# A change to a kernel

A Trainium2 kernel in raw Bass. Each change is traced through the code before it is run; then its result is given, and at the end why.

## The inputs

From the reference program:

~~~python
D_MODEL = 1024
BATCH = 1
SEQ = 512
DEPTH = 1
CHUNK = 64
N_META = 16
Q_BLOCK = 128
EPS = 1e-6
NEG_INF = -1e30
ROPE_BASE = 10000.0
FOX_HEADS = 8
FOX_HEAD_DIM = D_MODEL // (2 * FOX_HEADS)
FOX_WIDTH = FOX_HEADS * FOX_HEAD_DIM
MLA_HEADS = 8
MLA_NOPE_DIM = 64
MLA_ROPE_DIM = 32
MLA_V_DIM = D_MODEL // (2 * MLA_HEADS)
MLA_Q_RANK = D_MODEL // 4
MLA_KV_RANK = D_MODEL // 8
MLA_QK_DIM = MLA_NOPE_DIM + MLA_ROPE_DIM
MLA_WIDTH = MLA_HEADS * MLA_V_DIM
D_MIX = FOX_WIDTH + MLA_WIDTH
IN_SPLITS = (FOX_WIDTH, FOX_WIDTH, FOX_WIDTH, FOX_HEADS, FOX_WIDTH,
             MLA_Q_RANK, MLA_KV_RANK, MLA_ROPE_DIM, MLA_WIDTH)
D_IN = sum(IN_SPLITS)
CTX_LEN = 256
GRID_W = 64
D_MIX_2 = D_MODEL
HEAD_DIM = 64
ATT_HEADS = 8
ATT_KV_HEADS = 2
GQA_GROUP = ATT_HEADS // ATT_KV_HEADS
D_ATT = ATT_HEADS * HEAD_DIM
D_ATT_KV = ATT_KV_HEADS * HEAD_DIM
ATT_SCALE = HEAD_DIM ** -0.5
ROPE_THETA = 10000.0
ROPE_PAIRS = HEAD_DIM // 4
RWKV_HEADS = 8
RWKV_HEAD = 64
D_DECAY_LORA = 64
def setup_inputs(seed=0):
    out = dict(first_inputs(seed))
    for name, value in second_inputs(seed + 1).items():
        if name != "x":
            out[name + "_2"] = value
    return out
def setup_inputs(seed=0):
    import zlib
    import numpy as np
    out = dict(_drawn_inputs(seed))
    spreads = {}
    factors = {'q_norm': 4.3,
     'kv_norm': 2.828,
     'ctx_2': 4.161,
     'c_ctx_2': 3.316,
     'b_ada_2': 7.604,
     'q_gain_2': 8.0,
     'k_gain_2': 8.0,
     'decay_up_2': 8.0,
     'iclr_a0_2': 5.594,
     'iclr_up_2': 3.306,
     'k_k_2': 3.521,
     'k_a_2': 3.224,
     'lnx_g_2': 8.0,
     'lnx_b_2': 54.134,
     'ln1_b_2': 2.947,
     'ln2_b_2': 2.918}
    for name, (base, spread) in spreads.items():
        noise = np.random.default_rng([zlib.crc32(name.encode()), seed]).standard_normal(out[name].shape)
        drawn = base * np.exp(spread * noise) if base else spread * noise
        out[name] = __import__('jax').numpy.asarray(drawn.astype(out[name].dtype))
    for name, factor in factors.items():
        out[name] = (out[name] * factor).astype(out[name].dtype)
    return out
~~~

## The kernel

This version passes the check below. Parts that the changes do not touch are left out, as marked.

~~~python
from contextlib import ExitStack
import concourse.bass as bass
from concourse import mybir
F32 = mybir.dt.float32
ALU = mybir.AluOpType
ACT = mybir.ActivationFunctionType
AX = mybir.AxisListType.X
P = 128
D = 1024
KT = D // P
SEQ, META, CTX = 512, 16, 256
QT = SEQ // P
# ... lines 13 to 20 left out
BANK = 512
# ... lines 22 to 25 left out
NEG = -1e30
CONST = {}
_at = 0
for _name, _w in (("ident", 128), ("causal", 128), ("mcos", 80), ("msin", 80),
                  ("qcos", 64), ("qsin", 64), ("acos", 128), ("asin", 128),
                  ("ident2", 64), ("headsum", 32),
                  ("headspread", 512), ("slot", 64), ("blockones", 128), ("groupsum", 2)):
    CONST[_name] = (_at, _w)
    _at += _w
# ... lines 35 to 41 stand in the diff
VEC = {}
_at = 0
for _name, _w in (("norm_pre", 8), ("q_norm", 2), ("kv_norm", 1), ("b_f", 1), ("cvec", 16), ("b_ada", 48),
                  ("mu", 14), ("w0", 8), ("a0", 8), ("k_k", 4), ("k_a", 4), ("r_k", 4), ("lnx_g", 4), ("lnx_b", 4)):
    VEC[_name] = (_at, _w)
    _at += _w
# ... lines 48 to 54 stand in the diff
    ("xT", KT * 528, LOAD, PROJ1),
    ("fqT", 8 * SEQ, PROJ1, FOX), ("fkT", 8 * 528, PROJ1, FOX), ("fv", 5 * 512, PROJ1, FOX),
    ("cum", 528, PROJ1, FOX), ("fox_cum", 528, PROJ1, PROJ1), ("fgate", 4 * 512, PROJ1, FOX), ("mgate", 4 * 512, PROJ1, MLA),
    ("cqkv", 5 * 424, PROJ1, PROJ1), ("mixT", 8 * SEQ, FOX, MOD),
    ("prob", 4 * 640, PROJ1, FOX), ("probT", 4 * 640, FOX, FOX), ("mprob", 4 * 640, MLAPREP, MLA),
    ("mprobT", 4 * 640, MLA, MLA), ("gprob", 4 * 768, GQA, GQA), ("gprobT", 4 * 768, GQA, GQA), ("scaled", 256, FOX, MLA), ("factor", 256, FOX, GQA),
    ("qrot", 3 * 512, PROJ2, QTURN),
    ("cqT", 2 * 528, PROJ1, MLAPREP), ("ckvT", 528, PROJ1, MLAPREP), ("krT", 528, PROJ1, MLAPREP),
    ("qrow", 4 * 768, MLAPREP, MLAPREP), ("rtmp", 2 * 512, MLAPREP, MLAPREP), ("krow", 5 * 32, PROJ1, PROJ1), ("ktmp", 256, PROJ1, PROJ1),
# ... lines 64 to 77 left out
    ("yacc", 4 * 512, RWKV, RWPOST), ("scan", N_SCAN * 512, RWKV, RWPOST), ("rwT", 4 * 512, RWPOST, ROUTE),
# ... lines 79 to 89 left out
def place():
    def order(t):
        return t[0] != "xring", t[0] not in ("const", "vec", "small", "mod"), first.index(t[0]) if t[0] in first else 99, -(t[3] - t[2]), -t[1]
# ... lines 93 to 110 left out
    raise AssertionError(("no place for", high))
JOBS = []
_ada = 0
for _name, _n, _engines in (("cqkv", 4, "d"), ("cmeta", 1, "d"), ("fv", 4, "da"), ("fmeta", 1, "d"), ("flog", 1, "d"),
                            ("fgate", 4, "a"), ("cq", 2, "d"), ("ckv", 1, "d"), ("kr", 1, "d"), ("fq", 4, "da"), ("fk", 4, "da"), ("mgate", 4, "a")):
    for _i in range(_n):
        JOBS.append((PROJ1, _name, _i, _engines[_i % len(_engines)]))
# ... lines 118 to 125 left out
for _ph, _name, _i, _ in JOBS:
    if _name == "ada" or (_name not in ("adac", "cmeta", "fmeta", "flog", "cq", "ckv", "kr") and _i == 0):
        PROJ1_UNITS.append((_name, _i))
# ... lines 129 to 150 left out
def unit_list(w):
    def cols(m, lo, n):
        return (m[:, lo:lo + n].rearrange("(k p) n -> p k n", p=P), m.shape[0] // P, n)
    def rows(m, half):
        return m.rearrange("(p k) n -> p k n", k=KT)[:, 4 * half:4 * half + 4, :], 4, D
# ... lines 156 to 159 left out
    for name, i in PROJ1_UNITS:
        src, k, n = cols(w["w_ada_2"][0], i * 512, 512) if name == "ada" else cols(w_in, *part[name])
        units.append((src, k, n + 8 if name == "cqkv" else n))
# ... lines 163 to 172 left out
STAGES = {
    "dve_stage": (
# ... lines 175 to 177 left out
        "o_var ").split(),
    "act_stage": (
# ... lines 180 to 182 left out
        "o_ss o_std ").split(),
    "pe_stage": (
        "gt1_rep gt2_rep aff_turned rank_turned ").split(),
# ... lines 186 to 190 left out
def program(nc, w, out):
    at, top = place()
    with ExitStack() as ctx:
        arena = ctx.enter_context(nc.sbuf_tensor("arena", [P, top], F32))
        ring = ctx.enter_context(nc.sbuf_tensor("ring", [P, RING, SLOT], F32))
        PS = ctx.enter_context(nc.psum_tensor("PS", [P, 8 * BANK], F32))
        x1_dram = nc.dram_tensor("x1_scratch", (P, 4 * D), F32, kind="Internal").ap()
        sems = {}
        def sem(name):
            if name not in sems:
                sems[name] = ctx.enter_context(nc.semaphore(name))
            return sems[name]
        def stage(name):
            return sem(next(k for k, v in STAGES.items() if name in v))
        def after(name):
            return stage(name), next(v.index(name) + 1 for v in STAGES.values() if name in v)
        def T(name, lo=0, n=None, p=(0, P)):
            off, size = at[name]
            assert lo + (size - lo if n is None else n) <= size, name
            return arena[p[0]:p[1], off + lo:off + (size if n is None else lo + n)]
        def C(name, lo=0, n=None, p=(0, P)):
# ... lines 212 to 223 left out
        def bank(b, lo=0, n=BANK, p=(0, P)):
            return PS[p[0]:p[1], b * BANK + lo:b * BANK + lo + n]
# ... lines 226 to 289 left out
        def _(sp):
            sp.dma_start(C("ident"), w["consts"][:, 0:P]).then_inc(sem("ident_loaded"), 16)
# ... lines 292 to 296 left out
            for i, (src, k, n) in enumerate(units[:U_EXP]):
# ... lines 298 to 304 left out
                sp.dma_start(unit(i)[:, :, 0:416] if i == UNIT_OF["cqkv"] else unit(i), src).then_inc(loaded(i)[0], 16)
            for x, (src, _, _) in enumerate(units[U_EXP:]):
# ... lines 307 to 313 left out
                sp.dma_start(unit(U_EXP + x), src).then_inc(loaded(U_EXP + x)[0], 16)
        NMEANS = {"o": 0}
        def stats_act(act, link, tag, srcs, mean, junk):
            for i, (src, n) in enumerate(srcs):
                if mean:
                    act.wait_ge(sem("nmean_ready"), NMEANS[tag] + i + 1)
                link(act.activation(T(junk, 0, D, (0, n)), src, ACT.Square,
# ... lines 321 to 326 left out
        def tile_stats(dve, link, src, i, name):
            dve.bn_stats(bn_parts[:, 0, :], src[:, 0:512])
            link(dve.bn_stats(bn_parts[:, 1, :], src[:, 512:1024]))
# ... lines 330 to 339 left out
        def row_mean(dve, link, tag, i, src):
            link(dve.tensor_reduce(st_sum[:, i:i + 1], src, AX, ALU.add))
# ... lines 342 to 375 left out
        def att_scores(kind, qt, r):
            lo = 2 * r * BANK + (128 if kind == "gqa" else 248 if qt == 3 else 0)
            return PS[:, lo:lo + att_width(kind, qt)]
        def tails(G):
            return sum(1 for g in range(G + 1) if g >= 2 * PAIRS or g % PAIRS >= 12)
        def att_pe(pe, kind):
            for i in range(PAIRS + 2):
                if i < PAIRS:
                    G, qt, j = BASE[kind] + i, i // 4, i % 4
                    q0 = qt * P
                    for r in range(2):
# ... lines 387 to 390 left out
                        if kind == "gqa":
                            for half in range(2):
                                rows = (half * 64, half * 64 + 64)
                                mm = pe.matmul(s[:, half * 384:half * 384 + 384], gqT[rows[0]:rows[1], h, q0:q0 + P],
                                               gkD[rows[0]:rows[1], h // 4, :], start=True, stop=True)
                        else:
# ... lines 397 to 401 left out
                            if kind == "fox":
                                mm = pe.matmul(s[:, n - P:n], C("ident"), C("causal"), start=False, stop=True)
                        mm.then_inc(sem("scores_ready"), 1)
                if 1 <= i < PAIRS + 1:
                    G, qt = BASE[kind] + i - 1, (i - 1) // 4
                    nk = att_chunks(kind, qt)
                    for r in range(2):
# ... lines 409 to 413 left out
                        for c in range(nk):
                            to = bank(4 + r, c * P, P) if c < 4 else bank(6, r * 256 + (c - 4) * P, P)
                            mm = pe.transpose(to, probs[kind][:, G % 2, r, c * P:c * P + P], C("ident"))
                        mm.then_inc(sem("probs_turned"), 1)
                if i >= 2:
# ... lines 419 to 437 left out
                    for r in range(2):
# ... lines 439 to 441 left out
                        mm = pe.matmul(bank(7, P, P, (64 * r, 64 * r + 64)), lhs, C("ident"), start=True, stop=True)
                    mm.then_inc(sem("pair_done"), 1)
        def att_act(act, kind):
            for i in range(PAIRS + 3):
                if i >= 3:
# ... lines 447 to 450 left out
                    act.activation(factor[:, G % 2, :], bank(7, P, P), ACT.Copy).then_inc(sem("factor_out"), 1)
# ... lines 452 to 461 left out
                if 1 <= i < PAIRS + 1:
# ... lines 463 to 467 left out
                    if nk > 4:
                        n = (nk - 4) * P
                        act.activation(probTs[kind][:, G % 2, :, 512:512 + n],
                                       bank(6).rearrange("p (r n) -> p r n", r=2)[:, :, 0:n], ACT.Copy)\
                            .then_inc(sem("tails_out"), 1)
                    else:
                        act.activation(probTs[kind][:, G % 2, 1, 0:nk * P], bank(5, 0, nk * P), ACT.Copy)\
# ... lines 475 to 515 left out
        def job_matmuls(pe, name, i, s):
            A, B = 2 * s, 2 * s + 1
# ... lines 518 to 523 left out
            elif name == "fk":
                u = unit(UNIT_OF[name])
                for b, t0 in ((A, 0), (B, 264)):
# ... lines 527 to 536 left out
            elif name in ("cq", "ckv"):
                pe.wait_ge(*after("cq_scaled"))
                f = 256 if name == "ckv" else i * P
                for t in range(5):
                    n = META if t == 4 else P
                    mm = pe.transpose(bank(A + t // 4, t % 4 * P, n), cqkv[0:n, t, f:f + P], ident[0:n, 0:n])
            elif name == "kr":
                krow = T("krow").rearrange("p (t n) -> p t n", n=32)
                for t in range(5):
                    n = META if t == 4 else P
                    mm = pe.transpose(bank(A + t // 4, t % 4 * P, n, (0, 32)), krow[0:n, t, :], ident[0:n, 0:n])
            elif name == "flog":
                pe.wait_ge(sem("slot_dve"), emptied([n for n, j in enumerate(JOBS) if j[1] == "fmeta"][0])[1])
                for t in range(4):
                    pe.transpose(bank(A, t * P, P, (0, 8)), cqkv[:, t, 416:424], ident)
                mm = pe.transpose(bank(B, 0, META, (0, 8)), cqkv[0:META, 4, 416:424], ident[0:META, 0:META])
# ... lines 553 to 567 left out
            elif name == "adac":
# ... lines 569 to 578 left out
                for m in range(4):
                    mm = pe.transpose(bank(A, m * P, P), row[:, m * P:m * P + P], ident)
            elif name == "mq":
                u = unit(U_UP)
                for b, lo, n in ((A, 0, 512), (B, 512, 256)):
# ... lines 584 to 590 left out
            elif name == "mk":
                u = unit(U_UP + 1)[:, 0, i * 128:i * 128 + 64]
                for b in (A, B):
                    mm = pe.matmul(bank(b, 0, 264, (0, 64)), u, T("ckvT", (b - A) * 264, 264), start=True, stop=True)
            elif name == "kksum":
                pe.wait_ge(sem("kksq_ready"), 4)
                for b, t0, n in ((A, 0, 512), (B, 512, 256)):
# ... lines 598 to 608 left out
            else:
                u = unit(U_IN2 + 2 + i // 4)
                for b, t0, n in ((A, CTX, SEQ), (B, 0, CTX)):
                    if (i < 4 or i == 13) and b == B:
# ... lines 613 to 620 left out
        def jobs_pe(pe, phase, before=None):
# ... lines 622 to 642 left out
        def job_empty(e, is_act, name, i, s):
            A, B = 2 * s, 2 * s + 1
            rows = META if i == 4 else P
            def copy(dst, src):
                return e.activation(dst, src, ACT.Copy) if is_act else e.tensor_copy(dst, src)
            if name == "fq":
                for q in range(2):
                    src = bank(A, 0, 512, (q * 64, q * 64 + 64))
                    to = fqT[0:64, 2 * i + q, :]
                    ins = e.activation(to, src, ACT.Copy, scale=FOX_SCALE) if is_act else \
                        e.tensor_scalar(to, src, FOX_SCALE, None, ALU.mult)
                return ins
            if name == "fk":
                for q in range(2):
                    half = (q * 64, q * 64 + 64)
                    copy(fkT[0:64, 2 * i + q, 0:264], bank(A, 0, 264, half))
                    ins = copy(fkT[0:64, 2 * i + q, 264:528], bank(B, 0, 264, half))
# ... lines 660 to 672 left out
            if name == "adac" and i in PERM:
                half, c = (i % 2 * 64, i % 2 * 64 + 64), i // 2 * 8
                return e.tensor_tensor(mod[half[0]:half[1], c:c + 8, :],
                                       bank(A, 0, 16, half).rearrange("p (c v) -> p c v", v=2),
                                       bc(T("vec", VEC["b_ada"][0] + c, 8, half), 2), ALU.add)
# ... lines 678 to 690 left out
            if name in ("cq", "ckv"):
# ... lines 692 to 694 left out
                return e.tensor_scalar(to[:, 512:528], bank(B, 0, META), gain, None, ALU.mult)
            if name == "kr":
                copy(T("krT", 0, 512, (0, 32)), bank(A, 0, 512, (0, 32)))
                return copy(T("krT", 512, META, (0, 32)), bank(B, 0, META, (0, 32)))
            if name == "flog":
                copy(T("cum", 0, 512, (0, 8)), bank(A, 0, 512, (0, 8)))
                return copy(T("cum", 512, META, (0, 8)), bank(B, 0, META, (0, 8)))
            if name == "mq":
                return copy(qrow[:, i, :], PS[:, A * BANK:A * BANK + 768])
# ... lines 704 to 707 left out
            if name == "mk":
                copy(mkT[0:64, i, 0:264], bank(A, 0, 264, (0, 64)))
                return copy(mkT[0:64, i, 264:528], bank(B, 0, 264, (0, 64)))
            if name == "kksum":
                return e.activation(kkn[0:8, :], PS[0:8, A * BANK:A * BANK + TOK2], ACT.Sqrt)
# ... lines 713 to 719 left out
            if not (i < 4 or i == 13):
                copy(raw[:, i % 2, 1:257], bank(B, 0, 256))
            return copy(raw[:, i % 2, 259:771], bank(A))
        def jobs_empty(e, which, phase, after=None):
# ... lines 724 to 736 left out
        ident = C("ident")
# ... lines 738 to 750 left out
        h2T = T("h2T").rearrange("p (b k t) -> p b k t", b=2, k=KT)
        router = T("router").rearrange("p (k e) -> p k e", e=EXP)
        aff = T("aff").rearrange("p (t e) -> p t e", e=EXP)
        pos = T("pos").rearrange("p (t e) -> p t e", e=EXP)
        hot = T("hot").rearrange("p (b t c) -> p b t c", b=2, t=4)
        hotg = T("hotg").rearrange("p (t c) -> p t c", t=4)
        hotT = T("hotT").rearrange("p (b t) -> p b t", b=2)
        xinT = T("xinT").rearrange("p (b k c) -> p b k c", b=2, k=KT)
        kkT = T("kkT").rearrange("p (j t) -> p j t", t=TOK2)
# ... lines 760 to 773 stand in the diff
            return PS[:, 2 * b * BANK:(2 * b + 2) * BANK].rearrange("p (d n) -> p d n", d=2)[:, :, half * 256:
                                                                                            half * 256 + 256]
        def pair4(b, half=0):
            return PS[:, 2 * b * BANK:(2 * b + 2) * BANK].rearrange("p (d s n) -> p d s n", d=2, n=64)[
                :, :, half * 4:half * 4 + 4, :]
        def pair_wide(b, part):
            return PS[:, 2 * b * BANK:(2 * b + 2) * BANK].rearrange("p (d s n) -> p d s n", d=2, n=128)[
                :, :, :, part * 64:part * 64 + 64]
        def both(name):
            return W[name].rearrange("p (d m) -> p d m", d=2)
        def both4(name):
            return W[name].rearrange("p (d j n) -> p d j n", d=2, n=64)
        def masks(name, i=0):
            return C(name, i * 256, 256).rearrange("p (s n) -> p s n", n=64).unsqueeze(1).broadcast_to([P, 2, 4, 64])
# ... lines 788 to 807 left out
        def rk_prod(j):
            return T("scan", (4 + j) * 512, 512)
        def kk_sq_all(n):
            return T("scan", 0, n)
        def rwkv_pe(pe):
            pe.wait_ge(sem("lora_loaded"), 48)
            A, B = "parity of the head", "parity of the pair"
# ... lines 815 to 817 left out
            def heads(frm, to):
                for j2 in range(2):
                    for r, c, d in CORNERS:
# ... lines 821 to 824 left out
                        yield 2 * j2 + jj, q, d
            def whole(x, where):
                def block(d, j, q):
                    i, o = half_other(where, j, q)
                    s = 4 * d + j // 2 * 2 + o
                    return x[i * 64:i * 64 + 64, s * 64:s * 64 + 64]
                return block
            def split(x, where, width=64, part=0):
                def block(d, j, q):
                    i, o = half_other(where, j, q)
                    lo = (4 * o + 2 * d + j // 2) * width + part * 64
                    return x[i * 64:i * 64 + 64, lo:lo + 64]
                return block
            def al_of(g):
# ... lines 839 to 846 stand in the diff
                    i, o = half_other(to, j, q)
                    at, s = (d, j // 2 * 2 + o) if by_direction else (o, 2 * d + j // 2)
                    lo = pcol(b, at, half) + s * 64
                    mm = pe.matmul(PS[i * 64:i * 64 + 64, lo:lo + 64], lhs(d, j, q), rhs(d, j, q),
                                   start=clear == "each" or clear == "bank" and (at, i) not in begun,
                                   stop=True, skip_group_check=(clear != "each"))
                    begun.add((at, i))
                return mm
            def turned(b, half, src):
                for d in range(2):
                    for j2 in range(2):
                        lo = pcol(b, d, half) + j2 * P
                        mm = pe.matmul(PS[:, lo:lo + P], src(d, j2), ident, is_transpose=True, start=(j2 == 0), stop=True,
                                       skip_group_check=True)
                return mm
            def opened(b, half, x):
                for q in range(2):
                    lo = pcol(b, q, half)
                    mm = pe.matmul(PS[:, lo:lo + 256], ident, x.rearrange("p (s q n) -> p q s n", q=2, n=64)[:, q],
                                   start=True, stop=True, skip_group_check=True)
                return mm
            def pairs_of(x):
                return lambda d, j2: x[:, d * 256 + j2 * P:d * 256 + j2 * P + P]
            def values_of(g):
                return lambda d, j2: T("vT", step_tok(g, d) * 4 + j2 * P, P)
            def two_products(b, lhs, g):
                n = 2 if g >= 4 else 1
                for j, q, d in heads(A, B):
                    i, o = half_other(B, j, q)
                    lo = (2 * b + o) * BANK + (2 * d + j // 2) * 128
                    mm = pe.matmul(PS[i * 64:i * 64 + 64, lo:lo + 64 * n], whole(W[lhs], A)(d, j, q),
# ... lines 878 to 890 left out
            def row_op(a):
                return whole(T("scan", SCAN.index("bkN") * 512 + a * 512, 512), B)
            for g in range(12):
                lat = g >= 4
# ... lines 895 to 897 left out
                turned(2, 1, values_of(g))
                product(2, 0, A, B, al_of(g), whole(W["bt"], A)).then_inc(sem("an_done"), 1)
                pe.wait_ge(sem("z_in"), g + 1)
                if g > 4:
                    pe.wait_ge(sem("y_added"), 2 * (g - 4))
                turned(3, 0, pairs_of(W["bt"]))
                turned(3, 1, pairs_of(W["kd"])).then_inc(sem("rows_done"), 1)
                if g:
                    pe.wait_ge(sem("s_summed"), g)
                two_products(1, "kd", g).then_inc(sem("ak_done"), 1)
                pe.wait_ge(sem("x0_ready"), g + 1)
# ... lines 909 to 918 stand in the diff
                            lora_products(g + 1)
                        pe.wait_ge(sem("ak_ready"), g + 1)
                        opened(1, 0, W["X"])
                    if lv == 2:
                        if g < 11:
                            pe.wait_ge(sem("z_in"), g + 2)
                        else:
                            pe.wait_ge(sem("rows_ready"), 2 * g + 2)
                        product(3, 0, B, A, split(W["AakT"], B), whole(W["vN"], B), clear="bank")\
                            .then_inc(sem("r1_begun"), 1)
                    if lv == 3:
                        pe.wait_ge(sem("r1_begun"), g + 1)
# ... lines 931 to 958 stand in the diff
                    pe.wait_ge(sem("rw_out"), j - 1)
                A = 3 * (j % 2)
                pe.wait_ge(sem("rk_prod"), j + 1)
                pe.matmul(bank(A + 1), C("blockones"), rk_prod(j), start=True, stop=True)
                pe.matmul(bank(A + 2), T("gateup", j * P, P), gl[:, 0:512], start=True, stop=True)
                pe.wait_ge(*after("yn_ready"))
                for c in range(8):
                    for q in range(2):
                        mm = pe.matmul(bank(A, c * 64, 64, (q * 64, q * 64 + 64)),
# ... lines 968 to 970 left out
            for c in range(8):
                mm = pe.matmul(bank(6 + c // 4, (c % 4) * P, P), mod[:, 16 + c, 0:1].broadcast_to([P, P]), ident,
                               start=True, stop=True)
            mm.then_inc(stage("gt1_rep"), 1)
        def experts_pe(pe):
            def gather(p):
                pe.wait_ge(sem("hot_ready"), p + 1)
                for half in range(2):
                    if p >= 1:
                        pe.wait_ge(sem("xin_dve" if half else "xin_act"), p)
                    if p >= 1 and half == 0:
                        pe.wait_ge(sem("hotT_ready"), p)
                    for k in range(4):
                        f = (4 * half + k) * P
                        for t in range(4):
                            mm = pe.matmul(bank(4 + half, k * P, P), xn[:, t, f:f + P], hot[:, p % 2, t, :],
                                           start=(t == 0), stop=(t == 3))
                    mm.then_inc(sem("gathered"), 1)
            def turn_hot(p):
                pe.wait_ge(sem("hotg_ready"), p + 1)
                pe.wait_ge(sem("xin_act"), p + 1)
                for t in range(4):
                    mm = pe.transpose(bank(4, t * P, P), hotg[:, t, :], ident)
# ... lines 994 to 1074 left out
        def rwkv_dve(dve, link):
# ... lines 1076 to 1085 left out
            def running_sums(g):
# ... lines 1087 to 1089 left out
                dve.tensor_tensor_scan(W["P"][:, 0:256], C("seg", 0, 256), W["sg"][:, 0:256], 0.0, ALU.mult, ALU.add)
            def other_sums(g):
                dve.tensor_tensor_scan(W["P"][:, 256:512][:, ::-1], C("seg", 256, 256)[:, ::-1],
# ... lines 1093 to 1096 left out
            def decayed(g):
                dve.wait_ge(sem("e_ready"), g + 1)
                for d in range(2):
                    tok = step_tok(g, d)
                    ins = dve.scalar_tensor_tensor(out=alrt[g % 2][:, 0, 4 * d:4 * d + 4, :],
                                                   in0=kkT[:, :, tok:tok + 64], scalar=-1.0,
                                                   in1=by("Ee", d), op0=ALU.mult, op1=ALU.mult)
                if g >= 4:
                    for d in range(2):
                        tok = step_tok(g, d) - CTX
                        ins = dve.tensor_tensor(alrt[g % 2][:, 1, 4 * d:4 * d + 4, :], rT[:, :, tok:tok + 64],
                                                by("Ei", d), ALU.mult)
                ins.then_inc(sem("rt_ready"), 1)
# ... lines 1110 to 1112 left out
            decayed(0)
            dve.wait_ge(sem("state_clear"), 1)
            for g in range(12):
                lat = g >= 4
                dve.wait_ge(sem("an_done"), g + 1)
                dve.tensor_tensor(W["X"].rearrange("p (s q n) -> p q s n", q=2, n=64), pair4(2), masks("pair0"), ALU.mult).then_inc(sem("x0_masked"), 1)
                dve.wait_ge(sem("x0_masked"), g + 1)
                x = W["X"].rearrange("p (s n) -> p s n", n=64)
                dve.tensor_tensor(x, x, rep(C("ident2"), 8), ALU.add).then_inc(sem("x0_ready"), 1)
                dve.wait_ge(sem("ak_done"), g + 1)
                ins = dve.tensor_tensor(both4("AakT"), pair_wide(1, 0), masks("strict"), ALU.mult)
# ... lines 1124 to 1131 stand in the diff
                            add_offsets(g + 1)
                        if lv == 2:
# ... lines 1134 to 1141 stand in the diff
                dve.wait_ge(sem("wc_ready"), g + 1)
                st = W["S"].rearrange("p (s n) -> p s n", n=64)
                dve.tensor_tensor(st, st, bc(wcs[g % 2], 64), ALU.mult).then_inc(sem("s_ready"), 1)
                if lat:
                    dve.wait_ge(sem("y_done_scan"), g - 3)
                    for d in range(2):
                        if g > 4 or d:
                            dve.wait_ge(sem("y_added"), 2 * (g - 4) + d)
                        y = yacc[:, :, (step_tok(g, d) - CTX) // 64, :].rearrange("p (s o) n -> p o s n", o=2)
                        dve.tensor_tensor(y, y, pair4(3, 1)[:, :, 2 * d:2 * d + 2, :], ALU.add)\
# ... lines 1152 to 1169 left out
            for j in range(4):
                A = 3 * (j % 2)
                dve.wait_ge(sem("rw_cols"), j + 1)
                link(dve.tensor_tensor(W["U"].rearrange("p (c n) -> p c n", n=64), vT[:, j, 4:12, :],
                                       bank(A + 1).rearrange("p (c n) -> p c n", n=64), ALU.mult))
                dve.wait_ge(sem("yn_affine"), j + 1)
                link(dve.tensor_tensor(rwT[:, j, :], rwT[:, j, :], W["U"], ALU.add))
                dve.tensor_tensor(rwT[:, j, :], rwT[:, j, :], bank(A + 2), ALU.mult).then_inc(sem("rw_out"), 1)
        @block.tensor
        def _(pe):
# ... lines 1180 to 1182 left out
            for k in range(KT):
# ... lines 1184 to 1186 left out
                for t in range(4):
                    pe.transpose(bank(A, t * P, P), xin[:, t, k * P:k * P + P], ident)
                pe.transpose(bank(A + 1, 0, META), xin[0:META, 4, k * P:k * P + P], ident[0:META, 0:META])\
# ... lines 1190 to 1201 left out
            for h in range(H):
                for t in range(4):
                    mm = pe.transpose(bank(h, t * P, P, (0, QK)), qrow[:, t, h * QK:h * QK + QK], ident)
# ... lines 1205 to 1208 left out
            def turn_normed(i, A):
                pe.wait_ge(sem("h_normed"), i + 1)
                for k in range(KT):
                    mm = pe.transpose(bank(A + k // 4, k % 4 * P, P), lnx[:, i, k * P:k * P + P], ident)
# ... lines 1213 to 1238 left out
            def turn_heads(t):
# ... lines 1240 to 1245 left out
                mm = pe.transpose(bank(b, 0, P), gkv[:, t, 0:P], ident)
                if t >= 2:
                    for j in range(4):
                        mm = pe.transpose(bank(2 + b, j * P, P), qn(t - 2)[:, j * P:j * P + P], ident)
# ... lines 1250 to 1282 left out
            def turn_xn(t):
                pe.wait_ge(sem("xn_ready"), t + 1)
                for k in range(KT):
                    mm = pe.transpose(bank(2 * t + k // 4, k % 4 * P, P), xn[:, t, k * P:k * P + P], ident)
# ... lines 1287 to 1305 left out
            for c in range(8):
                mm = pe.matmul(bank(2 + c // 4, (c % 4) * P, P), mod[:, 40 + c, 0:1].broadcast_to([P, P]), ident,
# ... lines 1308 to 1313 left out
            for t in range(4):
                mm = pe.transpose(bank(4, t * P, P, (0, EXP)), aff[:, t, :], ident)
            mm.then_inc(stage("aff_turned"), 1)
            pe.wait_ge(*after("rank_ready"))
            for t in range(4):
                mm = pe.transpose(bank(5, t * EXP, EXP), T("ln1", 0, 2048, (0, EXP))[:, 512 + t * P:512 + t * P + P],
                                  ident[0:EXP, 0:EXP])
# ... lines 1321 to 1325 left out
        def _(act):
# ... lines 1327 to 1337 left out
            for k in range(1, KT, 2):
                act.wait_ge(sem("x_turned"), k + 1)
                A = 2 * (k % 4)
                act.activation(xT[:, k, META:528], bank(A), ACT.Copy, scale=g[:, k:k + 1])
                act.activation(xT[:, k, 0:META], bank(A + 1, 0, META), ACT.Copy, scale=g[:, k:k + 1])\
# ... lines 1343 to 1373 left out
            for h in range(H):
                act.wait_ge(sem("q_turned"), h + 1)
                act.activation(mqT[0:QK, h, :], bank(h, 0, 512, (0, QK)), ACT.Copy, scale=MLA_SCALE)
# ... lines 1377 to 1390 left out
            for t in range(4):
                act.wait_ge(sem("y_done"), t + 1)
                act.activation(T("junk"), PS[:, t * 1024:t * 1024 + 1024], ACT.Square, accum_out=st_ss[:, t:t + 1])\
# ... lines 1394 to 1413 left out
            for t in range(6):
                act.wait_ge(sem("qk_turned"), t + 1)
                b = t % 2
                half = t // 3 * 64
                for gg in range(2):
                    ins = act.activation(gkD[half:half + 64, gg, t % 3 * P:t % 3 * P + P],
                                         bank(b, 0, P, (gg * 64, gg * 64 + 64)), ACT.Copy)
                if t >= 2:
                    for lo in (0, 64):
                        ins = act.activation(gqT[lo:lo + 64, 0:4, (t - 2) * P:(t - 1) * P],
                                             bank(2 + b, 0, 512, (0, 64)).rearrange("p (j t) -> p j t", j=4),
                                             ACT.Copy, scale=GQA_SCALE)
# ... lines 1426 to 1432 left out
            def rates(g):
                act.wait_ge(sem("z_in"), g + 1)
                if g:
                    act.wait_ge(sem("wc_ready"), g)
                act.activation(W["sg"], W["sg"], ACT.Tanh, scale=0.5).then_inc(sem("sg_tanh"), 1)
                act.activation(W["a"], W["a"], ACT.Tanh, scale=0.5).then_inc(sem("a_tanh"), 1)
            def key_factors(g):
                act.wait_ge(sem("a_tanh"), g + 1)
                for j in range(4):
                    ins = act.activation(both4("kd")[:, :, j, :], both4("a")[:, :, j, :], ACT.Identity,
                                         scale=kah[:, j:j + 1], bias=kao[:, j:j + 1])
                ins.then_inc(sem("kf_ready"), 1)
            def decays(g):
                act.wait_ge(sem("p_ready"), g + 1)
                act.activation(W["Ev"], W["P"], ACT.Exp, scale=DECAY).then_inc(sem("ev_ready"), 1)
                act.activation(W["Ei"], W["P"], ACT.Exp, scale=-DECAY).then_inc(sem("ei_ready"), 1)
            def decays_before(g):
                act.wait_ge(sem("ex_ready"), g + 1)
                act.activation(W["Ee"], W["Ee"], ACT.Exp, scale=-DECAY).then_inc(sem("e_ready"), 1)
            act.wait_ge(sem("ka_ready"), 1)
            rates(0)
            key_factors(0)
# ... lines 1455 to 1464 stand in the diff
                for d in range(2):
# ... lines 1466 to 1492 stand in the diff
                act.wait_ge(sem("rw_cols"), j + 1)
                act.activation(rwT[:, j, :], bank(3 * (j % 2)), ACT.Identity, scale=T("vec", VEC["lnx_g"][0] + j, 1),
                               bias=T("vec", VEC["lnx_b"][0] + j, 1)).then_inc(sem("yn_affine"), 1)
            phase_end(act)
            act.dma_start(T("x2"), x1_dram).then_inc(sem("x1_back"), 16)
            act.dma_start(T("ln1"), w["ln1"].broadcast_to([P, 2 * D])).then_inc(sem("ln1_loaded"), 16)
            act.dma_start(T("router"), w["router_w_2"][0].rearrange("(p k) e -> p k e", k=KT))\
                .then_inc(sem("router_loaded"), 16)
            act.wait_ge(*after("gt1_rep"))
            act.activation(T("grow"), PS[:, 6 * BANK:8 * BANK], ACT.Copy).then_inc(stage("gt1_ready"), 1)
# ... lines 1503 to 1519 left out
            act.activation(T("grow2"), PS[:, 2 * BANK:4 * BANK], ACT.Copy).then_inc(stage("gt2_ready"), 1)
# ... lines 1521 to 1527 left out
            def hot_left(p):
# ... lines 1529 to 1531 left out
                act.activation(hotT[:, p % 2, :], bank(4), ACT.Copy).then_inc(sem("hotT_ready"), 1)
            xin_half(0)
            hot_left(0)
            for e in range(EXP + 1):
                if e:
# ... lines 1537 to 1539 left out
                    act.activation(T("hidT", ((e - 1) % 2) * 512, 512), bank(2), ACT.Copy)\
# ... lines 1541 to 1559 left out
        def _(dve):
# ... lines 1561 to 1665 left out
            def normed(i, src):
                tile_stats(dve, link, src, i, f"hs{i}")
                dve.tensor_scalar(lnx[:, i, :], src, ln_rstd[:, i:i + 1], ln_nb[:, i:i + 1], ALU.mult, ALU.add)\
# ... lines 1669 to 1676 left out
            for t in range(4):
# ... lines 1678 to 1682 left out
                link(dve.scalar_tensor_tensor(out=ytmp[:, t % 2, :], in0=PS[:, t * 1024:t * 1024 + 1024],
# ... lines 1684 to 1773 left out
            def normed_keys(j):
                dve.wait_ge(sem("kk_spread"), j + 1)
                A = (4 + 2 * (j % 2)) * BANK
                dve.tensor_tensor(kkT[:, j, :], kkT[:, j, :], PS[:, A:A + TOK2], ALU.mult).then_inc(sem("kk_ready"), 1)
# ... lines 1778 to 1806 left out
            for t in range(4):
                x = x2[:, t, :]
                dve.wait_ge(sem("y_done"), 4 + t + 1)
                link(dve.tensor_tensor(xn[:, t, :], PS[:, t * 1024:t * 1024 + 1024], T("grow"), ALU.mult))
# ... lines 1811 to 1912 left out
        def _(pool):
# ... lines 1914 to 1988 left out
                pool.tensor_tensor(W["kd"], W["kd"], W["Ev"], ALU.mult).then_inc(sem("eb_ready"), 1)
                pool.wait_ge(sem("ei_ready"), g + 1)
                for d in range(2):
                    ins = pool.tensor_copy(wcs[g % 2].rearrange("p (o d s) -> p d s o", o=2, d=2)[:, d],
                                           by("Ei", d)[:, :, 63 if d == 0 else 0].rearrange("p (s o) -> p s o", o=2))
                ins.then_inc(sem("wc_ready"), 1)
            pool.memset(T("yacc"), 0.0)
            pool.memset(W["S"], 0.0).then_inc(sem("state_clear"), 1)
# ... lines 1997 to 2005 stand in the diff
            pool.wait_ge(sem("gate_loaded"), 16)
            phase_end(pool)
            phase_end(pool)
            phase_end(pool)
def constants():
    import numpy as np
    c = {n: np.zeros((P, wd), np.float32) for n, (_, wd) in list(CONST.items()) + list(SCANC.items())}
    p = np.arange(P)[:, None]
    n128, n64 = np.arange(P)[None, :], np.arange(64)[None, :]
    c["ident"][:] = p == n128
# ... lines 2016 to 2028 left out
        for a, q in enumerate((posn // 64, posn % 64)):
            ang = (q.astype(np.float32)[:, None] * inv[None, :]).astype(np.float32)
            c["acos"][:, t * 32 + a * 16:t * 32 + a * 16 + 16] = np.cos(ang)
            c["asin"][:, t * 32 + a * 16:t * 32 + a * 16 + 16] = np.sin(ang)
    s = p % 64
    for d in range(2):
        lo, o = slice(d * 128, d * 128 + 128), np.arange(128)[None, :] % 64
        before = (s < o) if d == 0 else (s > o)
# ... lines 2037 to 2043 stand in the diff
            c["levelT"][:, lvl] = block & ((s > o) if d == 0 else (s < o))
        seg = np.ones((4, 64))
        seg[:, 0 if d == 0 else 63] = 0
        c["seg"][:, d * 256:d * 256 + 256] = seg.reshape(1, 256)
    c["ident2"][:] = s == n64
    for j in range(4):
        for q in range(2):
            c["headsum"][q * 64:q * 64 + 64, j * 8 + 2 * j + q] = 1
# ... lines 2052 to 2069 left out
        lo, n = VEC[name]
# ... lines 2071 to 2106 left out
~~~

## The check

Each version is built for the chip and then run in the instruction-level simulator with its race detector on. The run must end, and the outputs must be finite and agree with the reference within bounds. A version can fail by a data race, a semaphore race, a deadlock, NaN or inf, wrong values, a read of memory that it has not written, or a refusal by the build. The simulator fills memory that was never written with NaN and refuses most reads of bytes that still belong to an earlier tile. The race detector takes semaphore waits and drains, with what follows from them, as order. Queue order serves between TensorE's matmuls and transposes, except in the row-tile case below; on another engine it does not order a compute instruction's write after an earlier compute instruction's read, whatever the distance. It also counts as data races, when nothing orders them, two engines on one PSUM bank and 32-partition quadrant, reads included; two matmuls from different row tiles of one tiling mode into one bank and quadrant; and two Pool instructions in which different Q7 cores both read or both write the same 16 partitions, the cores being counted from each operand's start partition. A wait on an engine's compute instruction covers its earlier compute instructions. Most reads of SBUF or PSUM bytes last written under another tensor's name are refused, padding included.

## Change 1, to the kernel above

~~~diff
--- before.py
+++ after.py
@@ -35,7 +35,7 @@
 NCONST = _at
 SCANC = {}
 _at = 0
-for _name, _w in (("strict", 256), ("incl", 256), ("pair0", 256), ("levelT", 5 * 256), ("seg", 512)):
+for _name, _w in (("strict", 256), ("incl", 256), ("pair0", 256), ("levelT", 3 * 256), ("farT", 256), ("seg", 512)):
     SCANC[_name] = (_at, _w)
     _at += _w
 NSCANC = _at
@@ -48,7 +48,7 @@
 NVEC = _at
 (LOAD, PROJ1, FOX, MLAPREP, MLA, OUT1, MOD, PROJ2, QTURN, GQA, RWKV, RWPOST, OUT2, ROUTE, EXPERTS,
  FINAL) = range(16)
-N_SCAN = 25
+N_SCAN = 26
 LIVES = [
     ("const", NCONST, LOAD, FINAL), ("vec", NVEC, LOAD, FINAL), ("small", 608, LOAD, FINAL),
     ("xin", 5 * D, LOAD, LOAD), ("junk", D, LOAD, MOD), ("junk2", D, FINAL, FINAL),
@@ -760,14 +760,13 @@
         yacc = T("yacc").rearrange("p (j c n) -> p j c n", j=4, n=64)
         lora = T("lora").rearrange("p (d n) -> p d n", d=2)
         SCAN = ("sg", "a", "P", "Ei", "Ev", "Ee", "kd", "alrt0", None, "alrt1", None, "bt", "S", "vN", "R1", "U",
-                "AbT", None, "X", "XT", "Z", "AakT", "ArkT", "bkN", None)
+                "AbT", "ArbT", "X", "XT", "Z", "AakT", "ArkT", "bkN", None, "L")
         assert len(SCAN) == N_SCAN
         W = {n: T("scan", i * 512, 512) for i, n in enumerate(SCAN) if n}
         alrt = [T("scan", SCAN.index(f"alrt{b}") * 512, 1024).rearrange("p (a s n) -> p a s n", a=2, n=64)
                 for b in range(2)]
         bkN = T("scan", SCAN.index("bkN") * 512, 1024).rearrange("p (a d m) -> p d a m", d=2, a=2)
         kkn = T("kkn")
-        AbT = T("scan", SCAN.index("AbT") * 512, 1024).rearrange("p (s n) -> p s n", n=128)
         def pcol(b, d, half=0):
             return (2 * b + d) * BANK + half * 256
         def pair(b, half=0):
@@ -839,8 +838,6 @@
                 return lambda d, j, q: alrt[g % 2][q * 64:q * 64 + 64, 0, 4 * d + j, :]
             def rt_of(g):
                 return lambda d, j, q: alrt[g % 2][q * 64:q * 64 + 64, 1, 4 * d + j, :]
-            def ab_part(a):
-                return split(T("scan", SCAN.index("AbT") * 512, 1024), B, 128, a)
             def product(b, half, frm, to, lhs, rhs, clear="each", by_direction=False):
                 begun = set()
                 for j, q, d in heads(frm, to):
@@ -909,10 +906,11 @@
                 pe.wait_ge(sem("vn_ready"), g + 1)
                 turned(2, 0, pairs_of(W["X"])).then_inc(sem("xt_done"), 1)
                 pe.wait_ge(sem("at_ready"), g + 1)
-                for lv in range(1, 6):
+                for lv in range(1, 4):
                     if lv > 1:
-                        pe.wait_ge(sem("x_ready"), 4 * g + lv - 1)
-                    product(0, 0, B, A, ab_part(0), (whole if lv == 1 else split)(W["X"], B)).then_inc(sem("z_done"), 1)
+                        pe.wait_ge(sem("x_ready"), 2 * g + lv - 1)
+                    product(0, 0, B, A, whole(W["AbT"], B), (whole if lv == 1 else split)(W["X"], B))\
+                        .then_inc(sem("z_done"), 1)
                     if lv == 1:
                         if g < 11:
                             pe.wait_ge(sem("rows_ready"), 2 * g + 2)
@@ -931,28 +929,37 @@
                         if g:
                             pe.wait_ge(sem("s_ready"), g)
                         product(3, 0, A, A, al_of(g), split(W["S"], A), clear="no").then_inc(sem("r1_done"), 1)
-                    if lv == 5:
-                        product(1, 1, B, A, row_op(1), whole(W["vN"], B), clear="bank")
-                        if lat:
-                            pe.wait_ge(sem("r1_ready"), g + 1)
-                            product(3, 1, A, A, rt_of(g), split(W["S"], A), clear="bank")
-                    pe.wait_ge(sem("z_ready"), 5 * g + lv)
-                    pe.wait_ge(sem("xt_ready"), 6 * g + lv)
-                    if lv < 5:
+                    pe.wait_ge(sem("z_ready"), 4 * g + lv)
+                    pe.wait_ge(sem("xt_ready"), 5 * g + (1, 2, 4)[lv - 1])
+                    if lv < 3:
                         product(1, 0, A, B, whole(W["XT"], A), split(W["Z"], A), clear="no")\
                             .then_inc(sem("x_done"), 1)
                     product(2, 0, A, A, split(W["Z"], A), whole(W["XT"], A), clear="no", by_direction=True)\
                         .then_inc(sem("xt_done"), 1)
-                pe.wait_ge(sem("xt_ready"), 6 * g + 6)
+                    if lv == 1:
+                        turned(0, 1, pairs_of(W["AbT"])).then_inc(sem("xt_done"), 1)
+                pe.wait_ge(sem("xt_ready"), 5 * g + 5)
+                product(1, 0, A, B, whole(W["L"], A), whole(W["XT"], A)).then_inc(sem("z_done"), 1)
                 pe.wait_ge(sem("r1_ready"), g + 1)
-                product(0, 1, A, B, whole(W["XT"], A), split(W["R1"], A)).then_inc(sem("u_done"), 1)
+                product(0, 1, A, B, whole(W["XT"], A), split(W["R1"], A), clear="bank").then_inc(sem("u_done"), 1)
+                if lat:
+                    product(3, 1, A, A, rt_of(g), split(W["S"], A), clear="bank")
+                pe.wait_ge(sem("z_ready"), 4 * g + 4)
+                pe.wait_ge(sem("u_ready"), 4 * g + 1)
+                product(0, 1, B, B, split(W["X"], B), split(W["U"], B), clear="no").then_inc(sem("u_done"), 1)
+                pe.wait_ge(sem("u_ready"), 4 * g + 2)
+                product(1, 0, B, B, split(W["X"], B), split(W["U"], B)).then_inc(sem("u_done"), 1)
+                product(1, 1, B, A, row_op(1), whole(W["vN"], B), clear="bank")
+                pe.wait_ge(sem("u_ready"), 4 * g + 3)
+                product(0, 1, B, B, split(W["X"], B), split(W["Z"], B), clear="no").then_inc(sem("u_done"), 1)
                 if lat:
                     product(3, 1, B, A, split(W["ArkT"], B), whole(W["vN"], B), clear="no")
                     pe.wait_ge(sem("arb_ready"), g - 3)
-                pe.wait_ge(sem("u_ready"), g + 1)
+                pe.wait_ge(sem("u_ready"), 4 * g + 4)
                 product(1, 1, B, A, row_op(0), split(W["U"], B), clear="no").then_inc(sem("ds_done"), 1)
                 if lat:
-                    product(3, 1, B, A, ab_part(1), split(W["U"], B), clear="no").then_inc(sem("y_done_scan"), 1)
+                    product(3, 1, B, A, split(W["ArbT"], B), split(W["U"], B), clear="no")\
+                        .then_inc(sem("y_done_scan"), 1)
             pe.wait_ge(sem("gate_loaded"), 16)
             for j in range(4):
                 if j >= 2:
@@ -1124,8 +1131,8 @@
                 if lat:
                     ins = dve.tensor_tensor(both4("ArkT"), pair_wide(1, 1), masks("incl"), ALU.mult)
                 ins.then_inc(sem("ak_ready"), 1)
-                for lv in range(1, 6):
-                    dve.wait_ge(sem("z_done"), 5 * g + lv)
+                for lv in range(1, 4):
+                    dve.wait_ge(sem("z_done"), 4 * g + lv)
                     dve.tensor_tensor(both4("Z"), pair4(0), masks("levelT", lv - 1), ALU.mult).then_inc(sem("z_ready"), 1)
                     if g < 11:
                         if lv == 1:
@@ -1134,8 +1141,10 @@
                             running_sums(g + 1)
                         if lv == 3:
                             other_sums(g + 1)
-                        if lv == 5:
-                            decayed(g + 1)
+                dve.wait_ge(sem("z_done"), 4 * g + 4)
+                dve.tensor_tensor(both4("X"), pair4(1), masks("farT"), ALU.mult).then_inc(sem("z_ready"), 1)
+                if g < 11:
+                    decayed(g + 1)
                 dve.wait_ge(sem("ds_done"), g + 1)
                 dve.tensor_tensor(both("S"), both("S"), pair(1, 1), ALU.add).then_inc(sem("s_summed"), 1)
                 dve.wait_ge(sem("s_summed"), g + 1)
@@ -1455,10 +1464,11 @@
             decays(0)
             decays_before(0)
             for g in range(12):
-                n = 128 if g >= 4 else 64
                 act.wait_ge(sem("ab_done"), g + 1)
-                act.activation(AbT[:, :, 0:n], PS[:, 0:2 * BANK].rearrange("p (s n) -> p s n", n=128)[:, :, 0:n],
-                               ACT.Copy).then_inc(sem("at_ready"), 1)
+                act.activation(W["AbT"].rearrange("p (s q n) -> p q s n", q=2, n=64), pair_wide(0, 0), ACT.Copy)\
+                    .then_inc(sem("at_ready"), 1)
+                if g >= 4:
+                    act.activation(both4("ArbT"), pair_wide(0, 1), ACT.Copy).then_inc(sem("rb_ready"), 1)
                 act.wait_ge(sem("x0_masked"), g + 1)
                 act.activation(both("vN"), pair(2, 1), ACT.Copy).then_inc(sem("vn_ready"), 1)
                 act.wait_ge(sem("rows_done"), g + 1)
@@ -1466,27 +1476,31 @@
                     act.activation(bkN[:, d], bank(6 + d).rearrange("p (a m) -> p a m", a=2), ACT.Copy)\
                         .then_inc(sem("rows_ready"), 1)
                     if d == 0:
-                        act.wait_ge(sem("xt_done"), 6 * g + 1)
+                        act.wait_ge(sem("xt_done"), 5 * g + 1)
                         act.activation(both("XT"), pair(2, 0), ACT.Copy).then_inc(sem("xt_ready"), 1)
-                for lv in range(1, 6):
-                    if lv < 5:
-                        act.wait_ge(sem("x_done"), 4 * g + lv)
+                for lv in range(1, 4):
+                    if lv < 3:
+                        act.wait_ge(sem("x_done"), 2 * g + lv)
                         act.activation(both("X"), pair(1, 0), ACT.Copy).then_inc(sem("x_ready"), 1)
-                    act.wait_ge(sem("xt_done"), 6 * g + lv + 1)
+                    act.wait_ge(sem("xt_done"), 5 * g + (2, 4, 5)[lv - 1])
                     act.activation(both("XT"), pair(2, 0), ACT.Copy).then_inc(sem("xt_ready"), 1)
-                    if lv == 1 and g < 11:
-                        rates(g + 1)
+                    if lv == 1:
+                        act.wait_ge(sem("xt_done"), 5 * g + 3)
+                        act.activation(both("L"), pair(0, 1), ACT.Copy).then_inc(sem("xt_ready"), 1)
+                        if g < 11:
+                            rates(g + 1)
                     if lv == 2 and g < 11:
                         key_factors(g + 1)
-                    if lv == 3:
-                        act.wait_ge(sem("r1_done"), g + 1)
-                        act.activation(both("R1"), pair(3, 0), ACT.Copy).then_inc(sem("r1_ready"), 1)
-                        if g < 11:
-                            decays(g + 1)
-                    if lv == 4 and g < 11:
+                act.wait_ge(sem("r1_done"), g + 1)
+                act.activation(both("R1"), pair(3, 0), ACT.Copy).then_inc(sem("r1_ready"), 1)
+                for n in range(4):
+                    act.wait_ge(sem("u_done"), 4 * g + n + 1)
+                    act.activation(both("Z" if n == 2 else "U"), pair(1, 0) if n == 2 else pair(0, 1), ACT.Copy)\
+                        .then_inc(sem("u_ready"), 1)
+                    if n == 0 and g < 11:
+                        decays(g + 1)
+                    if n == 1 and g < 11:
                         decays_before(g + 1)
-                act.wait_ge(sem("u_done"), g + 1)
-                act.activation(both("U"), pair(0, 1), ACT.Copy).then_inc(sem("u_ready"), 1)
             act.wait_ge(*after("yvar_ready"))
             act.activation(ystd, yvar, ACT.Sqrt).then_inc(stage("ystd_ready"), 1)
             for j in range(4):
@@ -1997,9 +2011,8 @@
             factors(0)
             for g in range(12):
                 if g >= 4:
-                    pool.wait_ge(sem("at_ready"), g + 1)
-                    arb = AbT.rearrange("p (d j) n -> p d j n", d=2)[:, :, :, 64:128]
-                    pool.tensor_tensor(arb, arb, masks("incl"), ALU.mult).then_inc(sem("arb_ready"), 1)
+                    pool.wait_ge(sem("rb_ready"), g - 3)
+                    pool.tensor_tensor(both4("ArbT"), both4("ArbT"), masks("incl"), ALU.mult).then_inc(sem("arb_ready"), 1)
                 if g < 11:
                     factors(g + 1)
             pool.wait_ge(sem("lora_loaded"), 48)
@@ -2037,7 +2050,8 @@
         c["strict"][:, lo] = before
         c["incl"][:, lo] = before | (s == o)
         c["pair0"][:, lo] = (s // 2 == o // 2) & ((s > o) if d == 0 else (s < o))
-        for lv in range(1, 6):
+        c["farT"][:, lo] = (s // 16 < o // 16) if d == 0 else (s // 16 > o // 16)
+        for lv in range(1, 4):
             b = 2 ** lv
             lvl = slice(lv * 256 - 256 + d * 128, lv * 256 - 128 + d * 128)
             block = (s // (2 * b) == o // (2 * b)) & (s // b != o // b)
~~~

### Trace

1. The diff, hunk by hunk.
 - SCANC: `levelT` 5*256 to 3*256, new `farT` 256 (256 columns fewer).
 - `N_SCAN` 25 to 26 (512 columns more).
 - SCAN names: `ArbT` takes the unnamed slot after `AbT`, `L` is appended, the 1024-wide `AbT` view goes.
 - `ab_part` goes.
 - PE: three levels, `x_ready` 2 per step, `z_ready` 4, `xt_ready` 5, a new `turned(0, 1, ...)`, then a far product and four U steps in pairs 0 and 1.
 - DVE: three Z maskings, one `farT` masking into X, `decayed` moved.
 - ACT: `AbT` and `ArbT` split, new `L` copy, four `u_ready` copies.
 - Pool: waits on `rb_ready`, masks `ArbT`.
 - constants: `farT` built, three levels.

2. Banks. `pcol(b, d, half)` is `(2*b+d)*BANK + half*256`. Pair 0 is banks 0,1; pair 1 is banks 2,3; pair 2 is 4,5; pair 3 is 6,7. Halves 0 and 1 share each bank, and every operand here spans 128 partitions, so all four quadrants are in play. The Trainium skill's PSUM page says two engines on one bank and quadrant at once collide, even at disjoint columns.

3. Is the new layout of `AbT` right? Source `pair_wide(0, 0)` is (o, s=2d+j//2, n). The destination `"p (s q n) -> p q s n"` puts it at (2s+o)*64 = (4d+2(j//2)+o)*64, which is what `whole(..., B)` reads. `ArbT` keeps (o, s), as `split` reads. The added `L` is `AbT` turned in 128x128 blocks, landing in layout A whole. These agree.

4. Is the algebra right? After levels 1 to 3, X inverts the 16-wide blocks. `product(1, 0, A, B, whole(W["L"], A), whole(W["XT"], A))` gives AbT @ XT, the transpose of N = X·Ab. For d=0 `farT` keeps `s // 16 < o // 16`, the far part of a transposed lower-triangular matrix; since X is block diagonal, masking afterwards equals masking Ab. N then has N⁴ = 0. U0 = X·R1; the second step adds N·U0; the third forms Z = N·(U0+N·U0); the fourth adds N·Z, giving (I+N+N²+N³)U0. The values hold.

5. Do the counts meet? `z_ready` and `z_done`: 3 + 1 = 4 per step. `x_done`, `x_ready`: levels 1, 2, so 2. `xt_done` on PE: initial 1, level 1 product 2, turned 3, level 2 gives 4, level 3 gives 5; ACT waits 1, then 2, 3, 4, 5 at the matching places. PE's waits on `xt_ready` are 5g+1, +2, +4, then +5. `u_done` and `u_ready` are 4 each. For g=0 and g=11 the numbers are 1..4 and 45..48. `rb_ready` and `arb_ready` start at g=4 with value 1. No cycle shows: ACT copies R1 after level 3, while PE raises `r1_done` inside level 3 before it needs `r1_ready`.

6. Does `turned(0, 1, ...)` strike DVE's read of Z? It writes banks 0,1 after `pe.wait_ge(sem("z_ready"), 4 * g + lv)` with lv=1, and `z_ready` is raised by the masking that reads `pair4(0)`. That closes.

7. Does anything keep PE out of banks 0,1 while ACT copies L? ACT at level 1, in order: X copy raising `x_ready` to 2g+1, XT copy raising `xt_ready` to 5g+2, then `act.wait_ge(sem("xt_done"), 5 * g + 3)` and `act.activation(both("L"), pair(0, 1), ACT.Copy)` raising it to 5g+3. PE, after the turned transposes, enters lv=2: `pe.wait_ge(sem("x_ready"), 2 * g + lv - 1)`, which is 2g+1, then `product(0, 0, B, A, whole(W["AbT"], B), ...)`. For g=0 that wait is `x_ready` >= 1, met by the X copy, two ACT copies before the L copy. A wait covers only earlier instructions of ACT. The product writes columns 0..255 of banks 0 and 1 while ACT reads columns 256..511 of the same banks. No other PE wait lies between the turned transposes and this product. The next `xt_ready` wait is 5g+2, after the product and still short of the L copy's 5g+3. The pair is unordered for every g.

8. DVE at level 2 adds to it: it waits `z_done` 4g+2 and reads `pair4(0)` in banks 0,1; nothing relates that to the L copy either. At lv=3 the wait `x_ready` 2g+2 comes from an ACT copy later than L, so that trip is covered.

9. The tail, bank pair 1. PE issues `product(1, 0, B, B, split(W["X"], B), split(W["U"], B)).then_inc(sem("u_done"), 1)`, making `u_done` 4g+3. ACT with n=2 then reads `pair(1, 0)`, banks 2,3. PE's next line is `product(1, 1, B, A, row_op(1), whole(W["vN"], B), clear="bank")`, which writes banks 2,3 half 1, and only afterwards comes `pe.wait_ge(sem("u_ready"), 4 * g + 3)`. ACT's read and PE's write of the same banks are again unordered. A second fault of the same kind.

10. Other tail accesses. The first `product(0, 1, ..., clear="bank")` follows `z_ready` 4g+3, so Z's read is over. The accumulating products into (0,1) follow `u_ready` 4g+1 and 4g+3, covering ACT's U reads. The `farT` masking reads banks 2,3 on z_done 4g+4, and PE waits `z_ready` 4g+4 before rewriting them. X overwritten by DVE was last read by PE at level 3's `product(0, 0)`, before the matching `z_done`. These are closed.

11. Space: scan grows 2 KiB per partition and constants shrink 1 KiB; the placement total is in left-out lines and cannot be formed. Operand legality: each ACT and DVE operand has at most one PSUM input, and Pool touches only SBUF `ArbT`.

12. Weighing. Layout, algebra and counts hold. The first fault met is in step g=0, level 2: PE's write into banks 0,1 beside ACT's L copy, with no wait between on any schedule; the tail repeats the pattern in banks 2,3. The race detector should report a PSUM data race. The open doubt is only the unseen space total.

Verdict before the run: it fails with a data race (chance of passing: 4 in 100).

### Result

The version failed with a data race.

~~~text
PsumBankConflict: PSUM bank conflict (core 0): Activation READ(PS) and the earlier PE WRITE(PS) both use PSUM bank 0, partitions 0-31, and nothing orders them: the earlier instruction is PE instruction #2259 and engine Activation is only synchronized with PE instructions through #2250.
Prior Instruction I-3327 :  PE Matmult out=[dt.float32@PS_set+64:[[4096, 64], [1, 64]]] in=[dt.float32@arena_set+18112:[[36760, 64], [1, 64]], dt.float32@arena_set+17152:[[36760, 64], [1, 64]]] start_tensor_calc=True stop_tensor_calc=True tile_size=(64, 64) tile_position=(0, 0) 
Current Instruction I-11052 : ACT Activation wait:S[xt_done]>=3 out=[dt.float32@arena_set+21632:[[36760, 128], [1, 512]]] in=[dt.float32@PS_set+256:[[4096, 128], [512, 2], [1, 256]], 0, 1, 0] func=ActivationFunctionType.Copy  update:S[xt_ready]++1
~~~

## Trying a fix

Step 7 found this fault: the `L` copy, waiting `xt_done` >= 3 and reading from PS+256, is unordered with PE #2259 in bank 0; ACT is synchronized through #2250 only. Level 2 needs `xt_ready` 5g+3; step 9's `row_op(1)` product needs `u_ready` 4g+3 first.

~~~diff
--- before.py
+++ after.py
@@ -910,4 +910,5 @@
                     if lv > 1:
                         pe.wait_ge(sem("x_ready"), 2 * g + lv - 1)
+                        pe.wait_ge(sem("xt_ready"), 5 * g + 3)
                     product(0, 0, B, A, whole(W["AbT"], B), (whole if lv == 1 else split)(W["X"], B))\
                         .then_inc(sem("z_done"), 1)
@@ -950,6 +951,6 @@
                 pe.wait_ge(sem("u_ready"), 4 * g + 2)
                 product(1, 0, B, B, split(W["X"], B), split(W["U"], B)).then_inc(sem("u_done"), 1)
+                pe.wait_ge(sem("u_ready"), 4 * g + 3)
                 product(1, 1, B, A, row_op(1), whole(W["vN"], B), clear="bank")
-                pe.wait_ge(sem("u_ready"), 4 * g + 3)
                 product(0, 1, B, B, split(W["X"], B), split(W["Z"], B), clear="no").then_inc(sem("u_done"), 1)
                 if lat:
~~~

The `L` copy needs only the turned transposes, issued before the new wait, so no cycle arises. The moved product then follows ACT's read of `pair(1, 0)` and also the B-to-B product, whose row tiles differ in some quadrants of banks 2 and 3. No count changes. The remaining risk is a hidden race in left-out lines, the unseen space total, or values of the new algebra; passing is likely. Chance of passing: 80 in 100.

The patched version passed the check.

The run confirms that both orders together pass; no run tested the moved `row_op(1)` product alone, and the patched version was not run on a chip. The patch cures the fault. It gives up the overlap of the level 2 product with the copy of L, and of the `row_op(1)` product with ACT's copy of Z. At level 3 the added wait is already met, so it adds no order there.

## Why change 1 failed

The deciding rule comes from the stated check: two engines in one PSUM bank and quadrant need an order, reads included, whatever the columns. Before the change half 1 of pair 0 held no copy in flight during the levels, and the `row_op(1)` product stood in level 5, after `x_ready` had covered ACT's last read of pair 1.

A chip is exposed too: the Trainium skill's PSUM page says overlapping accesses raise `PSUM_COLLISION` and corrupt reads, disjoint columns included. Whether the two overlap in time is not run.

The trace in hindsight. Step 7 decided it and holds. Step 2 is false in one detail: not every operand spans 128 partitions, since each matmul in `product` writes `PS[i * 64:i * 64 + 64, ...]`; only the product as a whole covers all four quadrants, and the verdict does not depend on it. The unordered tail pair of step 9 is not in the message, since the first race ended the run; the patched version issues the `row_op(1)` product behind `u_ready` 4g+3, so it lacks that fault. DVE's level 2 read, step 8, is closed by the same added wait, because the product that raises its `z_done` now follows the copy of L. The space doubt of step 11, resting on left-out placement lines, is settled: the program was built and ran. The algebra of step 4 is supported by the patched version, which keeps it.

To carry over. When a result is parked in the free half of a PSUM bank pair, check that every access by another engine to the same bank and quadrant, a read or a write in either half, is ordered before or after the copy that empties it. A count raised by that copy or by a later compute instruction of its engine orders a waiting access after the copy; a count raised by an earlier copy does not.
